# A change to a kernel

A Trainium2 kernel in raw Bass. Each change is traced through the code before it is run; then its result is given, and at the end why.

## The inputs

From the reference program:

~~~python
D_MODEL = 1024
BATCH = 1
SEQ = 512
DEPTH = 1
NSA_HEADS = 8
NSA_KV_GROUPS = 2
NSA_HEAD_DIM = 64
CMP_BLOCK = 32
CMP_STRIDE = 16
CMP_HIDDEN = 128
SEL_BLOCK = 64
SEL_TOPK = 8
WINDOW = 512
Q_BLOCK = 128
GLA_HEADS = 4
GLA_DK = 64
GLA_DV = 128
GLA_CHUNK = 64
GLA_LOWRANK = 16
GLA_TAU = 16.0
D_FF = 2816
EPS = 1e-6
NEG_INF = -1e30
FORCE = 1e9
NSA_Q_W = NSA_HEADS * NSA_HEAD_DIM
NSA_KV_W = NSA_KV_GROUPS * NSA_HEAD_DIM
GLA_K_W = GLA_HEADS * GLA_DK
GLA_V_W = GLA_HEADS * GLA_DV
D_MIX = NSA_Q_W + GLA_V_W
IN_SPLITS = (NSA_Q_W, NSA_KV_W, NSA_KV_W, NSA_KV_W, NSA_KV_W, NSA_KV_W, NSA_KV_W, NSA_HEADS * 3, GLA_K_W, GLA_K_W, GLA_V_W, GLA_V_W, GLA_LOWRANK)
D_IN_PROJ = sum(IN_SPLITS)
D_POOL = D_MODEL
POOL_GROUPS = 4
POOL_GROUP_DIM = D_POOL // POOL_GROUPS
POOL_WINDOWS = (2, 4, 8, 16)
D_MLSTM = D_MODEL
MLSTM_HEADS = 4
HEAD_DIM = D_MLSTM // MLSTM_HEADS
N_DIRS = 2
CONV_WIDTH = 5
CHUNK = 128
N_BRANCHES = 2
NEG_INIT = -1e30
_drawn_inputs = setup_inputs
def setup_inputs(seed=0):
    out = dict(first_inputs(seed))
    for name, value in second_inputs(seed + 1).items():
        if name != "x":
            out[name + "_2"] = value
    return out
def setup_inputs(seed=0):
    import zlib
    import numpy as np
    out = dict(_drawn_inputs(seed))
    spreads = {}
    factors = {'ffn1_norm': 3.915,
     'nsa_pe_k': 64.0,
     'nsa_pe_v': 32.961,
     'gla_norm': 21.793,
     'ffn2_norm': 5.996,
     'conv_qk_b_2': 8.0,
     'b_igate_2': 51.494,
     'nsa_w1_k': 5.354,
     'nsa_w2_k': 5.082}
    for name, (base, spread) in spreads.items():
        noise = np.random.default_rng([zlib.crc32(name.encode()), seed]).standard_normal(out[name].shape)
        drawn = base * np.exp(spread * noise) if base else spread * noise
        out[name] = __import__('jax').numpy.asarray(drawn.astype(out[name].dtype))
    for name, factor in factors.items():
        out[name] = (out[name] * factor).astype(out[name].dtype)
    return out
~~~

## The kernel

This version passes the check below. Parts that the changes do not touch are left out, as marked.

~~~python
from contextlib import ExitStack
import concourse.bass as bass
import numpy as np
from concourse import mybir
F32 = mybir.dt.float32
F32R = mybir.dt.float32r
I32 = mybir.dt.int32
ALU = mybir.AluOpType
ACT = mybir.ActivationFunctionType
AX = mybir.AxisListType
P = 128
T = 512
D = 1024
DC = D // P
TT = T // P
FF = 2816
FT = FF // P
EPS = 1e-6
NEG = -1e30
NH, NG, DH = 8, 2, 64
HPG = NH // NG
# ... lines 22 to 24 left out
GH, GDK, GDV, GC = 4, 64, 128, 64
LOWR = 16
MH, MD, MC = 4, 256, 128
NCH = T // MC
VW = MD + 1
# ... lines 30 to 32 left out
MT_KC, MT_VC, MT_GATE, MT_GK, MT_GQ, MT_Q, MT_VS, MT_VW, MT_KS, MT_KW, MT_GR, MT_GV = (
    0, 1, 2, 3, 5, 7, 11, 12, 13, 14, 15, 19)
MTILES = 23
def kept(t):
    return t if t < MT_Q else t - HPG
RING = 3
POOL_ADDS = 4
PV_BANK = 4
HALF_BANK, ADD_BANK = 5, 7
O_AT = 2 * P
GO_BANKS = (6, 7, 5, 6)
LIN_SLOTS = 3
# ... lines 45 to 65 left out
for _name, _width in (("ident", P), ("ones", P), ("eps", 1), ("one", 1), ("dist", T), ("keep", T),
                      ("gmask", P), ("cvalid", TT * NC32), ("slope", NH), ("upper", P), ("lower", P),
# ... lines 68 to 71 left out
FIRST_CONST = CONSTS["dist"][0]
PARAMS = {}
_at = 0
for _name, _width in (("g_ffn1", DC), ("g_mix", DC), ("g_ffn2", DC), ("g_final", DC), ("g_pre", DC),
                      ("g_post", DC), ("b_a", 2), ("g_gla", 1), ("pool_scale", DC), ("conv_w", 16 * CONV),
                      ("conv_b", 16), ("g_mlstm", DC), ("b_merge", 2 * DC), ("b_if", 1), ("pe", 32),
                      ("w2", 2 * DH), ("w_a2", GH * GDK)):
# ... lines 79 to 83 left out
        self.engine, self.sem, self.n, self.offset = engine, sem, 0, 0
# ... lines 85 to 93 left out
def build(nc, dram, out):
    with ExitStack() as ctx:
        def sb(name, shape, dt=F32, scope=ctx):
            return scope.enter_context(nc.sbuf_tensor(name, shape, dt))
        def sem(name):
            return ctx.enter_context(nc.semaphore(name))
        ps = ctx.enter_context(nc.psum_tensor("ps", [P, 8, T], F32))
# ... lines 101 to 112 left out
        g_col = sb("g_col", [P, GH * TT])
# ... lines 114 to 116 left out
        def c_(name):
            at, width = CONSTS[name]
            return const[:, at:at + width]
# ... lines 120 to 122 left out
        ident, ones = c_("ident"), c_("ones")
# ... lines 124 to 134 left out
        queries = sb("queries", [P, HPG, T], F32, own)
        own.close()
        o_hi = sb("o_hi", [P, HPG, T], F32R, mixer)
# ... lines 138 to 140 left out
        o_lo = sb("o_lo", [P, HPG, T], F32R, mixer)
# ... lines 142 to 144 left out
        pc_t = sb("pc_t", [P, NH, T], F32, mixer)
        third_t = pc_t[:, 4:4 + NG, :]
        gel_four, pc_t = pc_t[:, NG, 0:NG * HPG * NC32].rearrange("p (g n) -> p g n", g=NG), pc_t[:, 0:NG, :]
        own = ExitStack()
        gtmp = sb("gtmp", [P, 8, T], F32, own)
        own.close()
# ... lines 151 to 157 stand in the diff
        gel = sb("gel", [P, 2, NG * NC32], F32, mixer)
        kc_t = sb("kc_t", [P, NC32], F32, mixer)
# ... lines 160 to 165 stand in the diff
        state = sb("state", [P, 2, 2, GDV], F32, mixer)
        mixer.close()
        second = ExitStack()
        n_hi = sb("n_hi", [P, DC, T], F32R, second)
        n_lo = sb("n_lo", [P, DC, T], F32R, second)
# ... lines 171 to 206 left out
        prob = scr[:, 0:2 * RING, :]
# ... lines 208 to 213 left out
        o_tok = proj[:, kept(MT_GV):kept(MT_GV) + GH, :]
        square_junk = scr[:, 2 * RING, :]
        gated_v = proj[:, kept(MT_GR):kept(MT_GR) + GH, :]
# ... lines 217 to 235 left out
        bias_done = sem("bias_done")
        score_ready, neg_done, exp_done = sem("score_ready"), sem("neg_done"), sem("exp_done")
        prob_done, turn_ready, prob_t_done = sem("prob_done"), sem("turn_ready"), sem("prob_t_done")
        pv_done, oc_done = sem("pv_done"), sem("oc_done")
        o_hi_done, o_lo_done = sem("o_hi_done"), sem("o_lo_done")
        z_ready, gln_done, b_done, eb_done = sem("z_ready"), sem("gln_done"), sem("b_done"), sem("eb_done")
        kst_diff, kst_exp, kst_done = sem("kst_diff"), sem("kst_exp"), sem("kst_done")
        kst_turned, gv_turned = sem("kst_turned"), sem("gv_turned")
# ... lines 244 to 251 stand in the diff
        w_hi_done, w_lo_done = sem("w_hi_done"), sem("w_lo_done")
        unit_done = sem("unit_done")
        small_in = sem("small_in")
        x_in = [sem(f"x_in{c}") for c in range(DC // 2)]
        sq_done = sem("sq_done")
# ... lines 257 to 275 left out
        BATCH_PARTS = [((0, 3),), ((0, 0), (0, 2)), ((0, 1), (1, 1)), ((1, 0), (1, 2)), ((1, 3),)]
        PER_J = len(BATCH_PARTS)
        NBATCH = HPG * PER_J
        def parts_of(n):
            at, found = 0, []
            for i, (b, qt) in enumerate(BATCH_PARTS[n % PER_J]):
                w = (qt + 1) * P
                found.append((i, b, qt, at, w))
                at += w
            assert at == T
            return n // PER_J, found
        def parts_before(n):
            return sum(len(BATCH_PARTS[k % PER_J]) for k in range(n))
        def column(n, i, g):
            return 4 * (n % RING) + 2 * i + g
        HEADS_OF = [(h, h // 2, h % 2) for h in range(GH)]
# ... lines 292 to 337 left out
        NM_BANKS, IN_BANKS = (7, 3), (4, 5)
# ... lines 339 to 378 left out
        def _(pool):
# ... lines 380 to 383 left out
            def tails(first, end):
                if first % 2:
                    tail(first, 1)
                    first += 1
                with pool.Fori(first // 2, end // 2) as i:
                    for slot in range(2):
                        tail(2 * i + slot, slot)
# ... lines 391 to 397 stand in the diff
                nc.gpsimd.tensor_tensor(own, own, g_col[:, tt * GH:(tt + 1) * GH].unsqueeze(2).to_broadcast([P, GH, GDV]), ALU.mult
                                        ).then_inc(go_scaled, 1)
            for h in range(GH):
                pool.wait_ge(go_hi, h + 1)
                nc.gpsimd.tensor_tensor(h_lo[:, 4 + h, :], gated_v[:, h, :], h_hi[:, 4 + h, :].bitcast(F32), ALU.subtract
                                        ).then_inc(go_lo, 1)
            tails(U_MIXOUT + 2, NUNITS)
            for n in range(POOL_ADDS):
                pool.wait_ge(sum_done, n + 1)
                nc.gpsimd.tensor_tensor(sum_piece(n), sum_piece(n), x_piece(n), ALU.add).then_inc(x_out_pool, 1)
        @block.tensor
        def _(pe):
# ... lines 410 to 478 left out
            def ffn(u0, n, norm_of):
                def pair(i, first=False):
                    for f in range(2):
                        pe.wait_ge(hid_done, FT * n + 2 * i + f + 1)
                        for m in range(2):
# ... lines 484 to 492 left out
                            elif first and (f, m) == (1, 0):
# ... lines 494 to 532 left out
            def project():
                for u in range(MTILES):
# ... lines 535 to 539 left out
                    elif u == 2:
                        row_of_roots(1)
                    elif u == 3:
                        decay_arguments()
                    elif u == 4:
                        turn_gates()
                    elif u == 6:
                        compress(0)
                    elif u == 7:
                        compress(1)
                    elif u == 10:
                        compressed_heads()
                    elif u == 11:
                        turn_state_keys()
                    elif u == 12:
                        compressed_scores()
                    elif u == 13:
                        turn_values()
                    elif u == 17:
                        turn_compressed()
                    elif u == 20:
# ... lines 561 to 564 left out
                    elif u == 21:
                        scores(1)
                        turn_linear_values(1)
            def decay_arguments():
                pe.wait_ge(proj_done, 2 + MT_GATE + 1)
                r = slice(32, 32 + LOWR)
# ... lines 571 to 573 left out
            def turn_gates():
                for tt in range(TT):
                    at = slice(tt * P, (tt + 1) * P)
# ... lines 577 to 604 left out
            def compressed_scores():
                pe.wait_ge(proj_done, 2 + MT_Q + HPG)
# ... lines 607 to 637 left out
            def scores(n):
                j, parts = parts_of(n)
                for i, b, qt, at, w in parts:
                    for g in range(NG):
                        r = slice(g * DH, (g + 1) * DH)
                        if n >= 1 and i == 0:
                            pe.wait_ge(neg_done, 2 * parts_before(n) - 1 + g)
# ... lines 645 to 647 left out
            def attention():
                def turn(n):
                    for g in range(NG):
                        pe.wait_ge(prob_done, 2 * parts_before(n + 1) - 1 + g)
# ... lines 652 to 657 left out
                def values(n):
                    j, parts = parts_of(n)
# ... lines 660 to 677 left out
                def linear_scores(tt):
                    tok = slice(tt * P, (tt + 1) * P)
                    if tt == 0:
                        pe.wait_ge(gv_copied, GH)
                    else:
                        pe.wait_ge(o_copied, tt)
# ... lines 684 to 705 left out
                def linear_inter(n):
                    if n:
# ... lines 708 to 714 left out
                        mm.then_inc(a_used, 1)
                def linear_turn(tt):
                    pe.wait_ge(go_scaled, tt + 1)
# ... lines 718 to 964 left out
            to_stream(U_MIXOUT, 2, Joined(o_hi, h_hi), Joined(o_lo, h_lo),
                      lambda k: (o_lo_done, k + 2) if k < HPG else (go_lo, k - HPG + 1))
# ... lines 967 to 980 left out
        def _(act):
# ... lines 982 to 986 left out
            def load_root():
                nc.scalar.activation(spare[:, :], c_("one"), ACT.Sqrt)
            def load_exponential():
                nc.scalar.activation(spare[:, :], c_("one"), ACT.Exp)
            def squares(n, lo, hi):
                for c in range(lo, hi):
# ... lines 993 to 996 left out
                    nc.scalar.activation(scr[:, c, :], x[:, c, :], ACT.Square).then_inc(sq_done, 1)
            def raw_head(n, c, gain):
# ... lines 999 to 1002 left out
                nc.scalar.activation(h_hi[:, c, :], x[:, c, :], ACT.Copy, scale=weight(gain, c)).then_inc(raw_hi_done, 1)
            def root(n):
                act.wait_ge(ssq_done, n + 1)
                nc.scalar.activation(r_col[:, :], ps[:, 0, 0:TT], ACT.Sqrt, scale=1.0 / D, bias=c_("eps")).then_inc(rms_done, 1)
# ... lines 1007 to 1009 left out
            def root_of_both():
                act.wait_ge(ssq_done, 4)
                nc.scalar.activation(x_col[:, :], ps[:, 5, 0:TT], ACT.Sqrt, scale=1.0 / D, bias=c_("eps")).then_inc(rms_done, 1)
                act.wait_ge(mean_done, 1)
                nc.scalar.activation(r_col[:, :], g_col[:, 0:TT], ACT.Sqrt, scale=1.0 / D, bias=c_("eps")).then_inc(rms_done, 1)
# ... lines 1015 to 1057 left out
            def project():
# ... lines 1059 to 1061 left out
                def take(u):
# ... lines 1063 to 1065 left out
                    elif u == 2:
                        root_row(1)
                    elif MT_GR < u <= MT_GR + GH:
# ... lines 1069 to 1072 left out
                for u in range(MTILES):
# ... lines 1074 to 1076 left out
                    elif u == 4:
                        decay_arguments()
                    elif u == 5:
                        logarithms()
                    elif u in (6, 7):
                        decays(u - 6)
                    elif u == 8:
# ... lines 1084 to 1086 left out
                    elif u == 9:
# ... lines 1088 to 1092 left out
                        for g in range(NG):
                            own = gel[:, 1, g * NCMP:g * NCMP + NC32].unsqueeze(1).to_broadcast([P, HPG, NC32])
                            nc.scalar.activation(gel_four[:, g, :].rearrange("p (j n) -> p j n", j=HPG), own, ACT.Copy
                                                 ).then_inc(gel_done, 1)
                    elif u == 14:
# ... lines 1098 to 1100 left out
                    elif u == 18:
                        act.wait_ge(cmp_pe, 6)
                        nc.scalar.activation(pc_t[:, 1, :], ps[:, 5, :], ACT.Copy).then_inc(pct_done[1], 1)
                    elif u == 20:
                        load_exponential()
                        exponent(0)
                    elif u == 21:
# ... lines 1108 to 1110 left out
            def linear_values(h):
                act.wait_ge(gv_turned, h + 1)
                nc.scalar.activation(gv_tok[:, :, h * GDV:(h + 1) * GDV],
# ... lines 1114 to 1122 left out
            def decay_arguments():
                for m in range(2):
                    act.wait_ge(z_ready, m + 1)
                    nc.scalar.activation(gtmp[:, 4 * m, :], ps[:, 6 + m, :], ACT.Identity, bias=p_("b_a", m, m + 1))
                    link(nc.scalar.activation(gtmp[:, 4 * m + 1, :], ps[:, 6 + m, :], ACT.Abs, bias=p_("b_a", m, m + 1)))
            def logarithms():
                for m in range(2):
                    link(nc.scalar.activation(gtmp[:, 4 * m + 2, :], gtmp[:, 4 * m + 1, :], ACT.Exp, scale=-1.0))
                for m in range(2):
                    nc.scalar.activation(gtmp[:, 4 * m + 1, :], gtmp[:, 4 * m + 2, :], ACT.Ln, bias=c_("one")
                                         ).then_inc(gln_done, 1)
            def decays(m):
                b = gtmp[:, 4 * m + 3, :]
                act.wait_ge(b_done, m + 1)
                nc.scalar.activation(decay[:, m, :], b, ACT.Exp, scale=1.0 / 16).then_inc(eb_done, 1)
                nc.scalar.activation(gtmp[:, 4 * m + 1, :], b, ACT.Exp, scale=-1.0 / 16).then_inc(eb_done, 1)
                act.wait_ge(kst_diff, m + 1)
                nc.scalar.activation(gtmp[:, 4 * m + 2, :], gtmp[:, 4 * m + 2, :], ACT.Exp,
                                     scale=1.0 / 16).then_inc(kst_exp, 1)
            def exponent(n):
                for i, b, qt, at, w in parts_of(n)[1]:
                    for g in range(NG):
                        own, col = prob[:, 2 * (n % RING) + g, at:at + w], column(n, i, g)
                        act.wait_ge(neg_done, 2 * (parts_before(n) + i) + g + 1)
                        nc.scalar.activation(own, own, ACT.Exp, scale=-1.0, bias=nmax[:, col:col + 1],
                                             accum_out=psum_l[:, col:col + 1]).then_inc(exp_done, 1)
            def attention():
                def copy(n):
                    if n >= 3:
                        act.wait_ge(pv_done, n - 2)
                    for g in range(NG):
                        act.wait_ge(turn_ready, 2 * n + g + 1)
                        nc.scalar.activation(turned(n, g), ps[:, 2 + g, :], ACT.Copy).then_inc(prob_t_done, 1)
                def head_of(j):
# ... lines 1157 to 1171 stand in the diff
                for n in range(NBATCH):
                    if n == 0:
                        linear_values(2)
# ... lines 1175 to 1187 stand in the diff
                load_root()
                for h in range(2, GH):
                    linear_head(h)
                head_of(HPG - 1)
            def to_stream(u0, n, gain):
                for c in range(DC - 1):
                    head(unit(u0 + c + 2))
                    if c < HPG:
# ... lines 1196 to 1198 left out
                for c in range(HPG, DC):
# ... lines 1200 to 1202 left out
            def take_values(half):
                act.wait_ge(unit_done, U_VALUES[half] + V_UNITS)
                for tt in range(TT):
                    nc.scalar.activation(values_out_of(tt, half), ps[:, tt, :].rearrange("p (h d) -> p h d", h=2), ACT.Copy,
                                         scale=r_col[:, tt:tt + 1]).then_inc(values_out, 1)
# ... lines 1208 to 1230 left out
            def scale_x(c):
                nc.scalar.activation(x[:, c, :], x[:, c, :], ACT.Copy, scale=p_("g_final", c, c + 1)).then_inc(xg_done, 1)
            def gate_logarithms():
                act.wait_ge(gates_out, 1)
                z, bif = rows_of[3], p_("b_if")
                nc.scalar.activation(rows_of[0], z, ACT.Identity, bias=bif)
                link(nc.scalar.activation(rows_of[1], z, ACT.Abs, bias=bif))
                link(nc.scalar.activation(rows_of[2], rows_of[1], ACT.Exp, scale=-1.0))
                nc.scalar.activation(rows_of[1], rows_of[2], ACT.Ln, bias=c_("one")).then_inc(row_l, 1)
# ... lines 1240 to 1248 left out
            def mlstm(h, units=True, core=True):
# ... lines 1250 to 1255 left out
                def activate(j):
# ... lines 1257 to 1261 left out
                    nc.scalar.activation(qk[:, j, :], scr[:, 2 + j % 2, :], ACT.Silu, bias=p_("conv_b")[:, src]
                                         ).then_inc(qk_done, 1)
                def centre(j):
# ... lines 1265 to 1268 left out
                    nc.scalar.activation(scr[:, 2 + j % 2, :], ps[:, head_bank(j, core), :], ACT.Copy,
                                         scale=p_("conv_w")[:, bass.ds(at, 1)])
                def project(j):
# ... lines 1272 to 1277 left out
                    elif j < 6:
# ... lines 1279 to 1286 left out
                def squared():
                    act.wait_ge(num_done, 8 * p + 8)
                    act.wait_ge(num_ready, 8 * p + 8)
                    for c in range(NCH):
                        nc.scalar.activation(sq_junk[:, c, :], h_tok[:, c, :], ACT.Square, accum_out=ssq[:, c:c + 1]
                                             ).then_inc(hsq_done, 1)
                def root():
                    act.wait_ge(hsq_done, NCH * p + NCH)
                    nc.scalar.activation(r_col[:, :], ssq[:, :], ACT.Sqrt, scale=1.0 / MD, bias=c_("eps")
# ... lines 1296 to 1302 left out
                for j in range(HEAD_UNITS + 1):
# ... lines 1304 to 1312 left out
                    for i in () if units else GATE_B_AT_ACT[j]:
# ... lines 1314 to 1317 left out
                        nc.scalar.activation(merged[:, i, :], ps[:, i % 2, :], ACT.Sigmoid,
                                             bias=p_("b_merge", DC + i, DC + i + 1)).then_inc(ev_done, 1)
# ... lines 1320 to 1323 left out
            def merge_a():
                with act.Fori(0, DC // 2) as i:
                    for j in range(2):
# ... lines 1327 to 1329 left out
                        nc.scalar.activation(gate[:, j, :], ps[:, 4 + 2 * j, :], ACT.Sigmoid,
                                             bias=p_("b_merge")[:, bass.ds(2 * i + j, 1)]).then_inc(mg_sig, 1)
# ... lines 1332 to 1335 left out
            def pooled():
# ... lines 1337 to 1341 left out
                for j in range(DC):
# ... lines 1343 to 1352 left out
                    for tt in range(TT):
                        at = slice(tt * P, (tt + 1) * P)
                        ins = nc.scalar.activation(x[:, j, at], ps[:, 4 + j % 4, at], ACT.Copy, scale=x_col[:, tt:tt + 1])
                    ins.then_inc(xt_done, 1)
# ... lines 1357 to 1368 left out
            def output():
# ... lines 1370 to 1372 left out
                for tt in range(TT - 1):
                    act.wait_ge(out_done, tt + 1)
                    nc.scalar.activation(merged[:, 2 * (tt % 2):2 * (tt % 2) + 2, :], ps[:, 2 * tt:2 * tt + 2, :], ACT.Square,
                                         accum_out=g_col[:, tt:tt + 1]).then_inc(osq_done, 1)
# ... lines 1377 to 1379 left out
                for half in range(2):
                    act.wait_ge(out_done, TT + half)
                    nc.scalar.activation(merged[:, 2 + half, :], ps[:, 2 * TT - 2 + half, :], ACT.Square,
                                         accum_out=g_col[:, TT - 1 + half:TT + half]).then_inc(osq_done, 1)
                    act.wait_ge(osq_done, TT + half)
                    if half == 0:
                        nc.scalar.activation(g_col[:, TT - 1:TT], g_col[:, TT - 1:TT], ACT.Identity, scale=1.0 / D,
                                             bias=c_("eps")).then_inc(half_done, 1)
# ... lines 1388 to 1398 left out
            for c in range(DC):
# ... lines 1400 to 1403 left out
                elif c == 6:
# ... lines 1405 to 1425 left out
        def _(dve):
# ... lines 1427 to 1431 left out
            def add_square(n, c):
                dve.wait_ge(sq_done, DC * n + c + 1)
                if n == 3:
                    if c == 1:
                        chain.link(nc.vector.tensor_scalar(r_row[:, :], scr[:, 0, :], g_square[:, 0:1], None, ALU.mult))
                    chain.link(nc.vector.scalar_tensor_tensor(r_row[:, :], scr[:, c, :], g_square[:, c:c + 1], r_row[:, :],
                                                              ALU.mult, ALU.add))
                ins = nc.vector.tensor_tensor(scr[:, 0, :], scr[:, 0, :], scr[:, c, :], ALU.add)
                if c < DC - 1:
                    chain.link(ins)
                else:
                    ins.then_inc(sqsum_done, 1)
            def inverse(n):
                dve.wait_ge(rms_done, n + 1)
                nc.vector.reciprocal(r_col[:, :], r_col[:, :]).then_inc(rstd_done, 1)
            def inverse_of_both():
                dve.wait_ge(rms_done, 4)
                mean = g_col[:, 0:TT]
                chain.link(nc.vector.reciprocal(x_col[:, :], x_col[:, :]))
# ... lines 1451 to 1453 left out
                chain.link(nc.vector.reciprocal(r_col[:, :], r_col[:, :]))
                nc.vector.tensor_tensor(r_col[:, :], r_col[:, :], x_col[:, :], ALU.mult).then_inc(rstd_done, 1)
            def ffn(u0, n, norm_of, gain):
# ... lines 1457 to 1476 left out
                for half in range(2):
                    for d in range(4 * half, 4 * half + 4):
# ... lines 1479 to 1482 left out
                        nc.vector.scalar_tensor_tensor(x[:, d, :], ps[:, d, :], 0.5, x[:, d, :],
                                                       ALU.mult, ALU.add).then_inc(x_done, 1)
# ... lines 1485 to 1490 left out
            def take(first, end):
                for u in range(first, end):
                    dve.wait_ge(unit_done, U_PROJ + u + 1)
                    if MT_GQ <= u < MT_Q + HPG:
                        dst = queries[:, u - MT_Q, :] if u >= MT_Q else tile_(u)
                        ins = nc.vector.scalar_tensor_tensor(dst, ps[:, project_bank(u), :], DH ** -0.5, r_row[:, :],
                                                             ALU.mult, ALU.mult)
                    else:
                        ins = nc.vector.tensor_tensor(tile_(u), ps[:, project_bank(u), :], r_row[:, :], ALU.mult)
                    ins.then_inc(proj_done, 1)
            def beside_projections():
# ... lines 1502 to 1509 left out
                for s in range(2):
                    for half in range(2):
                        r = slice(half * DH, (half + 1) * DH)
                        for part in range(2):
# ... lines 1514 to 1516 left out
                            ins = nc.vector.tensor_tensor(rows[r, s, part * 8:part * 8 + 8, :, :], src,
                                                          pos.to_broadcast([DH, 8, NG, NCMP]), ALU.add)
                    ins.then_inc(rows_done, 1)
                take(5, 7)
                for m in range(2):
# ... lines 1522 to 1524 left out
                    nc.vector.tensor_tensor_scan(s[3], c_("keep"), s[2], 0.0, ALU.mult, ALU.add).then_inc(b_done, 1)
# ... lines 1526 to 1556 left out
                for g in range(NG):
                    hs = slice(g * HPG, (g + 1) * HPG)
                    psc = ps[:, 6 + g, :].rearrange("p (q h n) -> p q h n", q=TT, h=HPG)
                    ins = nc.vector.tensor_tensor(c_score[:, :, hs, :], psc, cb[:, :, hs, :], ALU.add)
                chain.link(ins)
# ... lines 1562 to 1564 left out
                chain.link(nc.vector.tensor_reduce(c_max[:, :], sc3, AX.X, ALU.max))
                nc.vector.tensor_tensor(sc3, sc3, rep_(c_max[:, :]), ALU.subtract).then_inc(cexp_ready, 1)
# ... lines 1567 to 1574 left out
                chain.link(nc.vector.tensor_reduce(c_sum[:, :], sc3, AX.X, ALU.add))
                chain.link(nc.vector.reciprocal(c_max[:, :], c_sum[:, :]))
                g0 = gate_tok[:, :, :].rearrange("p q (h b) -> p (q h) b", b=3)[:, :, 0]
                chain.link(nc.vector.tensor_tensor(c_sum[:, :], c_max[:, :], g0, ALU.mult))
                valid = c_("cvalid").rearrange("p (q n) -> p q n", q=TT).unsqueeze(2).to_broadcast([P, TT, NH, NC32])
                chain.link(nc.vector.tensor_tensor(c_score, c_score, valid, ALU.mult))
                nc.vector.tensor_tensor(sc3, sc3, rep_(c_sum[:, :]), ALU.mult).then_inc(cprob_done, 1)
                take(15, 19)
                dve.wait_ge(cmp_pe, 5)
                nc.vector.tensor_copy(pc_t[:, 0, :], ps[:, 4, :]).then_inc(pct_done[0], 1)
                take(19, 21)
                biases(0)
# ... lines 1587 to 1601 stand in the diff
                            dve.wait_ge(score_ready, 2 * parts_before(n + 1) - 1 + g)
# ... lines 1603 to 1609 stand in the diff
                    j, parts = parts_of(n)
                    sums = psum_l[:, column(n, 0, 0):column(n, 0, 0) + 2 * len(parts)]
                    dve.wait_ge(exp_done, 2 * parts_before(n + 1))
                    nc.vector.reciprocal(sums, sums).then_inc(rl_done, 1)
                    dve.wait_ge(rl_done, n + 1)
                    for i, b, qt, at, w in parts:
                        for g in range(NG):
                            h, col = j + HPG * g, column(n, i, g)
                            own = prob[:, 2 * (n % RING) + g, at:at + w]
                            nc.vector.tensor_scalar(own, own, psum_l[:, col:col + 1],
                                                    gate_tok[:, qt, 3 * h + b + 1:3 * h + b + 2], ALU.mult, ALU.mult
# ... lines 1621 to 1625 left out
                def linear_mask(tt):
# ... lines 1627 to 1629 left out
                    nc.vector.copy_predicated(intra[:, :, :, :],
                                              c_("gmask").bitcast(I32).unsqueeze(1).unsqueeze(1).to_broadcast([P, 2, 2, P]),
                                              ps[:, HALF_BANK:HALF_BANK + 2, 0:O_AT].rearrange("p e (m t) -> p e m t", m=2)).then_inc(a_done, 1)
                def linear_state(n):
# ... lines 1634 to 1636 left out
                    if n >= 2:
                        dve.wait_ge(a_used, n - 1)
                    for m in range(2):
                        at = n % 2 * 2 * GDV + m * GDV
                        new, add = state[:, m, (n + 1) % 2, :], ps[:, ADD_BANK, at:at + GDV]
                        if n == 0:
                            ins = nc.vector.tensor_copy(new, add)
                        else:
                            end = n * GC + GC - 1
                            ins = nc.vector.scalar_tensor_tensor(new, state[:, m, n % 2, :], decay[:, m, end:end + 1], add,
# ... lines 1647 to 1653 stand in the diff
                    dve.wait_ge(go_turned, tt + 1)
                    dve.wait_ge(gr_done, GH)
                    own = gated_v[:, :, tt * P:(tt + 1) * P]
                    nc.vector.scalar_tensor_tensor(own, ps[:, GO_BANKS[tt], :].rearrange("p (h t) -> p h t", h=GH), p_("g_gla"), own,
                                                   ALU.mult, ALU.mult).then_inc(go_done, 1)
                def linear(n):
                    tt, step = (n - 1) // LIN_SLOTS, (n - 1) % LIN_SLOTS
                    if 1 <= n <= TT * LIN_SLOTS:
                        if step == 0:
                            linear_mask(tt)
                        elif step == 1:
                            if tt:
                                linear_state(2 * tt - 1)
# ... lines 1667 to 1675 stand in the diff
                for n in range(NBATCH):
                    finish(n)
                    if n == 0:
                        take(22, 23)
# ... lines 1680 to 1688 stand in the diff
                for c in range(DC):
                    dve.wait_ge(unit_done, u0 + c + 1)
                    nc.vector.tensor_tensor(x[:, c, :], ps[:, 2 + c % 2, :], x[:, c, :], ALU.add).then_inc(x_done, 1)
                    if c < HPG:
                        raw_tail(n, c, gain)
                    if 1 <= c < DC - 1:
                        add_square(n, c)
                for c in range(HPG, DC):
# ... lines 1697 to 1722 left out
            def gates():
                fwd, bwd = slice(0, 32), slice(32, 64)
# ... lines 1725 to 1730 left out
                nc.vector.tensor_tensor_scan(b[fwd], keep[fwd], lf[fwd], 0.0, ALU.mult, ALU.add)
                chain.link(nc.vector.tensor_tensor_scan(b[bwd, ::-1], keep[bwd, ::-1], lf[bwd, ::-1], 0.0,
                                                        ALU.mult, ALU.add))
                chain.link(nc.vector.tensor_tensor(a[0:64], z[0:64], b[0:64], ALU.subtract))
                nc.vector.tensor_tensor_scan(cm[fwd], reset[fwd], a[fwd], NEG, ALU.add, ALU.max)
                chain.link(nc.vector.tensor_tensor_scan(cm[bwd, ::-1], reset[bwd, ::-1], a[bwd, ::-1], NEG,
                                                        ALU.add, ALU.max))
            def row_ends():
                fwd, bwd = slice(0, 32), slice(32, 64)
# ... lines 1740 to 1745 left out
                for s in range(NCH):
                    one = slice(s, s + 1)
                    chain.link(nc.vector.tensor_tensor(ma[:, one], cl[:, one], mb[:, one], ALU.max))
                    if s + 1 < NCH:
                        chain.link(nc.vector.tensor_tensor(mb[:, s + 1:s + 2], bl[:, one], ma[:, one], ALU.add))
# ... lines 1751 to 1755 left out
                for r in (fwd, bwd):
                    ins = nc.vector.tensor_tensor(chunks(raw_m, r), chunks(cm, r), spread(mb, r), ALU.max)
                chain.link(ins)
# ... lines 1759 to 1761 left out
                chain.link(nc.vector.tensor_tensor(raw_f, b[0:64], raw_m, ALU.add))
# ... lines 1763 to 1774 left out
            def mlstm(h, units=True, core=True):
                p = h - 1
                def convolve(j):
# ... lines 1778 to 1780 left out
                    for k in (0, 1, 3, 4):
                        tap, w = qk_pad[:, j % 2, k:k + T], p_("conv_w")[:, bass.ds(at + k, 1)]
                        ins = nc.vector.scalar_tensor_tensor(acc, tap, w, acc, ALU.mult, ALU.add)
                        if k < CONV - 1:
                            chain.link(ins)
                    ins.then_inc(conv_done, 1)
# ... lines 1787 to 1797 left out
                def keys():
                    for d in range(2):
                        ins = nc.vector.tensor_tensor(sel[:, d, :], ident[:, bass.ds(p + 32 * d, 1)].to_broadcast([P, P]),
                                                      ident[:, bass.ds(p + 32 * d + 64, 1)].to_broadcast([P, P]), ALU.add)
                    ins.then_inc(sel_done, 1)
# ... lines 1803 to 1809 left out
                def decays(d):
                    dve.wait_ge(nm_ready, 2 * p + d + 1)
                    for c in range(NCH):
                        at = slice(c * MC, (c + 1) * MC)
                        ins = nc.vector.scalar_tensor_tensor(d_mat[:, d, at], ps[:, NM_BANKS[d], at], a_tok[:, c, bass.ds(p + 32 * d, 1)],
                                                             c_(("upper", "lower")[d]), ALU.add, ALU.add)
                    ins.then_inc(dlog_done, 1)
                    dve.wait_ge(in_ready, 2 * p + d + 1)
                    for e in range(2):
                        ins = nc.vector.scalar_tensor_tensor(q_sc[:, d, e, :], qk[:, e, :], MD ** -0.5, ps[:, IN_BANKS[d], :],
                                                             ALU.mult, ALU.mult)
                    ins.then_inc(qs_done, 1)
# ... lines 1822 to 1827 left out
                def step(n):
                    s, d = STEPS[n]
                    c = chunk_of(s, d)
                    if s < NCH - 1:
# ... lines 1832 to 1835 left out
                        for e in range(2):
                            new, add = c_state[:, d, e, :], ps[:, add_bank(n) + e, 0:VW]
                            if s == 0:
                                ins = nc.vector.tensor_copy(new, add)
                            else:
                                at = bass.ds(p * NCH + d * MH * NCH + s, 1)
                                ins = nc.vector.scalar_tensor_tensor(new, new, keep_bc[:, at], add, ALU.mult, ALU.add)
                        ins.then_inc(c_done, 1)
# ... lines 1844 to 1847 left out
                    chain.link(nc.vector.reciprocal(den[:, d:d + 1], den[:, d:d + 1]))
# ... lines 1849 to 1851 left out
                    else:
                        nc.vector.scalar_tensor_tensor(h_tok[:, c, :], num, rden, h_tok[:, c, :], ALU.mult, ALU.add
                                                       ).then_inc(num_done, 1)
                def roots():
                    dve.wait_ge(hrms_done, p + 1)
                    nc.vector.reciprocal(r_col[:, :], r_col[:, :]).then_inc(hrstd_done, 1)
# ... lines 1858 to 1875 left out
                def run(needed, *parts):
                    for part, *arg in parts if needed else ():
# ... lines 1878 to 1905 left out
            def merge_a():
                with dve.Fori(0, DC // 2) as i:
                    chain.enter(i, 2)
                    for j in range(2):
# ... lines 1910 to 1914 left out
                        nc.vector.tensor_tensor(m, m, gate[:, j, :], ALU.add).then_inc(mg_done, 1)
# ... lines 1916 to 2000 left out
def constants():
    c = np.zeros((P, CONST_COLS), np.float32)
    def put(name, value):
        at, width = CONSTS[name]
# ... lines 2005 to 2010 left out
    dist = p[:, None] - (np.arange(T)[None, :] - (T - P))
# ... lines 2012 to 2078 left out
        at, width = PARAMS[name]
# ... lines 2080 to 2117 left out
~~~

## The check

Each version is built for the chip and then run in the instruction-level simulator with its race detector on. The run must end, and the outputs must be finite and agree with the reference within bounds. A version can fail by a data race, a semaphore race, a deadlock, NaN or inf, wrong values, a read of memory that it has not written, or a refusal by the build. The simulator fills memory that was never written with NaN and refuses most reads of bytes that still belong to an earlier tile.

## Change 1, to the kernel above

~~~diff
--- before.py
+++ after.py
@@ -151,7 +151,7 @@
         prob_t = sb("prob_t", [P, 4, T], F32, mixer)
         bias = sb("bias", [P, NG, T], F32, mixer)
         beyond = sb("beyond", [P, 2, T], F32, mixer)
-        nmax, psum_l = beyond[:, 0, 0:4 * RING], beyond[:, 1, 0:4 * RING]
+        biases_of = [bias, beyond]
         proj = sb("proj", [P, MTILES - HPG, T], F32, mixer)
         v_tok = sb("v_tok", [P, TT, 2, NG * DH], F32, mixer)
         gate_tok = sb("gate_tok", [P, TT, 3 * NH], F32, mixer)
@@ -160,6 +160,7 @@
         vc_tok = sb("vc_tok", [P, NG, DH], F32, mixer)
         c_max = sb("c_max", [P, TT * NH], F32, mixer)
         c_sum = sb("c_sum", [P, TT * NH], F32, mixer)
+        nmax, psum_l = c_max[:, 0:4 * RING], c_sum[:, 0:4 * RING]
         decay = sb("decay", [P, 2, T], F32, mixer)
         gv_tok = sb("gv_tok", [P, TT, GH * GDV], F32, mixer)
         intra = sb("intra", [P, 2, 2, P], F32, mixer)
@@ -244,8 +245,8 @@
         kst_copied, gv_copied = sem("kst_copied"), sem("gv_copied")
         a_ready, a_done, a_used, i_used = sem("a_ready"), sem("a_done"), sem("a_used"), sem("i_used")
         add_ready, state_done = sem("add_ready"), sem("state_done")
-        gsq_done, grms_done = sem("gsq_done"), sem("grms_done")
-        grstd_done, o_copied, go_scaled = sem("grstd_done"), sem("o_copied"), sem("go_scaled")
+        gsq_done, root_step = sem("gsq_done"), sem("root_step")
+        o_copied, go_scaled = sem("o_copied"), sem("go_scaled")
         rl_done = sem("rl_done")
         go_turned, go_done, go_hi, go_lo = sem("go_turned"), sem("go_done"), sem("go_hi"), sem("go_lo")
         raw_full = [sem("raw_full0"), sem("raw_full1")]
@@ -391,7 +392,20 @@
                 if end % 2:
                     tail(end - 1, 0)
             tails(U_FFN1, U_MIXOUT + 2)
-            pool.wait_ge(grstd_done, 1)
+            v, t, y = c_sum[:, 16:32], c_max[:, 16:32], g_col[:, :]
+            pool.wait_ge(gsq_done, GH * TT)
+            nc.gpsimd.tensor_scalar(v, y, 1.0 / GDV, EPS, ALU.mult, ALU.add).then_inc(root_step, 1)
+            pool.wait_ge(root_step, 1)
+            nc.gpsimd.tensor_scalar(y, v, -0.5, None, ALU.pow).then_inc(root_step, 1)
+            pool.wait_ge(root_step, 2)
+            nc.gpsimd.tensor_tensor(t, y, y, ALU.mult).then_inc(root_step, 1)
+            pool.wait_ge(root_step, 3)
+            nc.gpsimd.tensor_tensor(t, t, v, ALU.mult).then_inc(root_step, 1)
+            pool.wait_ge(root_step, 4)
+            nc.gpsimd.tensor_scalar(t, t, -0.5, 1.5, ALU.mult, ALU.add).then_inc(root_step, 1)
+            pool.wait_ge(root_step, 5)
+            nc.gpsimd.tensor_tensor(y, y, t, ALU.mult).then_inc(root_step, 1)
+            pool.wait_ge(root_step, 6)
             for tt in range(TT):
                 own = o_tok[:, tt, :].rearrange("p (h d) -> p h d", h=GH)
                 pool.wait_ge(o_copied, tt + 1)
@@ -1157,15 +1171,11 @@
                     act.wait_ge(oc_done, j + 1)
                     nc.scalar.activation(o_hi[:, j, :], ps[:, PV_BANK, :], ACT.Copy).then_inc(o_hi_done, 1)
                 def linear_squares(tt):
-                    act.wait_ge(a_used, 2 * tt + 1)
-                    for h, m, half in HEADS_OF:
-                        k, at = 2 * half + m, O_AT + m * P
-                        nc.scalar.activation(square_junk[:, k * P:(k + 1) * P], ps[:, HALF_BANK + half, at:at + P], ACT.Square,
+                    act.wait_ge(o_copied, tt + 1)
+                    for k in range(GH):
+                        at = slice(k * P, (k + 1) * P)
+                        nc.scalar.activation(square_junk[:, at], o_tok[:, tt, at], ACT.Square,
                                              accum_out=g_col[:, tt * GH + k:tt * GH + k + 1]).then_inc(gsq_done, 1)
-                def linear_root():
-                    act.wait_ge(gsq_done, GH * TT)
-                    nc.scalar.activation(g_col[:, :], g_col[:, :], ACT.Sqrt, scale=1.0 / GDV, bias=c_("eps")
-                                         ).then_inc(grms_done, 1)
                 def linear_head(h):
                     act.wait_ge(go_done, TT)
                     nc.scalar.activation(h_hi[:, 4 + h, :], gated_v[:, h, :], ACT.Copy).then_inc(go_hi, 1)
@@ -1175,13 +1185,11 @@
                         linear_values(3)
                     if n + 2 < NBATCH:
                         exponent(n + 2)
-                    if n and n % LIN_SLOTS == 0 and n <= TT * LIN_SLOTS:
-                        linear_squares(n // LIN_SLOTS - 1)
                     copy(n)
                     if n % PER_J == 1 and n > 1:
                         head_of(n // PER_J - 1)
-                    if n == TT * LIN_SLOTS + 1:
-                        linear_root()
+                    if n and n % LIN_SLOTS == 0 and n <= TT * LIN_SLOTS:
+                        linear_squares(n // LIN_SLOTS - 1)
                     if n == NBATCH - 1:
                         linear_head(0)
                         linear_head(1)
@@ -1587,15 +1595,18 @@
                 negative(0)
                 take(21, 22)
             def biases(j):
-                if j:
-                    dve.wait_ge(neg_done, 2 * parts_before(PER_J * j))
+                if j >= 2:
+                    dve.wait_ge(neg_done, 2 * parts_before(PER_J * (j - 1)))
                 for g in range(NG):
                     h = j + HPG * g
-                    ins = nc.vector.tensor_scalar(bias[:, g, :], c_("dist"), c_("slope")[:, h:h + 1], None, ALU.mult)
+                    ins = nc.vector.tensor_scalar(biases_of[j % 2][:, g, :], c_("dist"), c_("slope")[:, h:h + 1], None,
+                                                  ALU.mult)
                 ins.then_inc(bias_done, 1)
-                dve.wait_ge(bias_done, j + 1)
             def negative(n):
-                for i, b, qt, at, w in parts_of(n)[1]:
+                j, parts = parts_of(n)
+                if n % PER_J == 0:
+                    dve.wait_ge(bias_done, j + 1)
+                for i, b, qt, at, w in parts:
                     for g in range(NG):
                         col = column(n, i, g)
                         if i == 0:
@@ -1603,7 +1614,7 @@
                         if n >= RING and i == 0:
                             dve.wait_ge(turn_ready, 2 * (n - RING) + g + 1)
                         nc.vector.tensor_tensor_reduce(prob[:, 2 * (n % RING) + g, at:at + w], ps[:, g, at:at + w],
-                                                       bias[:, g, T - w:T], -1.0, 3.0e38, ALU.add, ALU.min,
+                                                       biases_of[j % 2][:, g, T - w:T], -1.0, 3.0e38, ALU.add, ALU.min,
                                                        nmax[:, col:col + 1]).then_inc(neg_done, 1)
             def attention():
                 def finish(n):
@@ -1647,7 +1658,7 @@
                                                                  ALU.mult, ALU.add)
                     ins.then_inc(state_done, 1)
                 def linear_copy(tt):
-                    dve.wait_ge(gsq_done, GH * (tt + 1))
+                    dve.wait_ge(a_used, 2 * tt + 1)
                     nc.vector.tensor_copy(o_tok[:, tt, :].rearrange("p (e d) -> p e d", e=2),
                                           ps[:, HALF_BANK:HALF_BANK + 2, O_AT:T]).then_inc(o_copied, 1)
                 def linear_out(tt):
@@ -1667,9 +1678,6 @@
                             linear_state(2 * tt)
                         else:
                             linear_copy(tt)
-                    elif n == TT * LIN_SLOTS + 2:
-                        dve.wait_ge(grms_done, 1)
-                        nc.vector.reciprocal(g_col[:, :], g_col[:, :]).then_inc(grstd_done, 1)
                     elif GO_SLOT <= n < GO_SLOT + TT:
                         linear_out(n - GO_SLOT)
                 negative(1)
@@ -1680,9 +1688,9 @@
                     if n % PER_J == 2 and n > 2:
                         tail_of(n // PER_J - 1)
                     if n + 2 < NBATCH:
-                        if (n + 2) % PER_J == 0:
-                            biases((n + 2) // PER_J)
                         negative(n + 2)
+                    if n % PER_J == 1 and n // PER_J < HPG - 1:
+                        biases(n // PER_J + 1)
                     linear(n)
                 tail_of(HPG - 1)
             def to_stream(u0, n, gain):
~~~

### Trace

1. Hunks in order.
 - Allocation: `nmax`, `psum_l` leave `beyond`; `biases_of = [bias, beyond]`.
 - `nmax`, `psum_l` become `c_max[:, 0:12]` and `c_sum[:, 0:12]`.
 - Semaphores: `grms_done`, `grstd_done` go, `root_step` comes.
 - Pool: six operations on `g_col`, `c_sum[:, 16:32]`, `c_max[:, 16:32]`.
 - ACT: `linear_squares` reads `o_tok` instead of banks 5 and 6, and waits on `o_copied`; `linear_root` goes; squares move after `copy(n)` and `head_of`.
 - DVE: `biases` alternates buffers, and its wait moves into `negative`.
 - DVE: `linear_copy` waits on `a_used`; the reciprocal slot goes; `biases` is called at `n % PER_J == 1`.

2. What did `beyond` hold outside its first 12 columns? `gtmp` is [P, 8, T], and its stack `own` is closed just before `prob_t` (4 T), `bias` (2 T) and `beyond` (2 T) are allocated. That is 8 T, so `beyond` plausibly lies on `gtmp[:, 6:8]`, the m=1 slots 2 and 3. ACT last uses these in `decays(1)`: `b = gtmp[:, 7, :]` and the Exp in `gtmp[:, 6, :]`. The key products and `turn_state_keys` come at u about 6 to 11, with some lines left out. The matching m=0 slots, `gtmp[:, 2:4]`, lie under `prob_t`, which the copies of `turned(n, g)` overwrite in early attention. The first full write of `beyond` is `biases(1)` in attention trip n=1, after score batches that follow the u=11 and u=12 work on the PE. The printed lines show no later reader; any reader in left-out lines cannot be judged.

3. Are the new homes of `nmax` and `psum_l` free? `column` reaches 4*2+2+1 = 11, and both arrays have TT*NH = 32 columns. The last printed read of `c_max` is `tensor_tensor(c_sum, c_max, g0)`, linked. The last read of `c_sum` is the operation that increments `cprob_done`. `negative(0)` comes on DVE after `dve.wait_ge(cmp_pe, 5)`, for PE work on the compressed probabilities. ACT writes `psum_l` in `exponent(0)`, after `wait_ge(cmp_pe, 6)` and after `neg_done` from a DVE operation behind `dve.wait_ge(cmp_pe, 5)`. The first read of each column follows its `accum_out` or its reduce output. Reuse after three batches is still held by `turn_ready, 2 * (n - RING) + g + 1`.

4. Bias trips. BATCH_PARTS has 1, 2, 2, 2, 1 parts, 8 per j, so 16 `neg_done` per j.
 - j=0: `bias`, `negative(0)` waits for `bias_done` 1.
 - n=1: `negative(3)` is issued, then `biases(1)` writes `beyond`. At n=3 `negative(5)` waits for 2, already issued.
 - n=6: `negative(8)` is issued, then `biases(2)` waits for `neg_done` 16, all of batches 0 to 4, and overwrites `bias`. Batches 5 to 9 read `beyond`. At n=8 `negative(10)` waits for 3.
 - n=11: `biases(3)` waits for 32, batches 5 to 9 finished, and overwrites `beyond`. At n=13 `negative(15)` waits for 4.
 - n=16: 16 // 5 = 3 is not below 3, so no call.
 Does DVE ever wait for something it issues later? Each increment precedes its wait in its own order, and the write-before-read distance is covered by the semaphore, as the Trainium skill's VectorE page requires when it warns that DRAIN does not make same-engine read-after-write safe.

5. Does `a_used >= 2*tt+1` cover both chunks of a tile? `linear_state(n)` waits for `a_used >= n - 1` before overwriting slot (n+1)%2, the one chunk n-1 used, so chunk k appears to give count k and chunk 0 none (the `if n:` branch is partly left out). Then 2*tt+1 is the tile's second chunk. The removed squares read the same PSUM columns on the same threshold, so this is consistent.

6. PSUM reuse after the ACT reader goes. `linear_copy` reads banks 5 and 6, columns 256 to 511. The next `linear_scores(tt)` waits for `o_copied, tt`, which the copy increments. `linear_turn(tt)` writes banks 6, 7, 5, 6 only after `go_scaled`, which needs `gsq_done` 16, which needs all four `o_copied`. Bank 7's state reads precede `linear_copy(3)` on DVE. No bank pair is left unordered, and ACT no longer touches those two banks here.

7. Indices of the squares. Old k = 2*half + m came from bank 5+half at 256+m*128. The copy puts that at (e d), e = half, d = m*128, so column half*256 + m*128 = k*128. The new slice `k * P` is the same data, and `g_col` column tt*4+k is unchanged. The source is [P, 128] in SBUF, written under `o_copied`.

8. Deadlock through ACT? DVE `linear_copy(tt)` falls at n = 3tt+3: 3, 6, 9, 12. ACT waits for it in the same trip, after `exponent(n+2)` and `copy(n)`. DVE in that trip needs `exp_done` of batch n (ACT trip n-2), scores n+2, turns of n-1 and `a_used`, and at n=12 also ACT's `head_of(1)` of trip 11, for `tail_of(1)`. At n=6 ACT runs `head_of(0)` first, waiting for `oc_done`; the PE may need `o_copied` 1 from trip 3, already free of ACT. The ACT squares feed nothing but Pool. At the last trip, n=12, they give `gsq_done` 16, before trip n=13 where the old root stood. `GO_SLOT` is left out, but the new source is available no later in ACT order. No cycle appears.

9. Pool chain. `gsq_done` 16 orders all ACT writes of `g_col`. Then v = y/128+EPS; y = v^-0.5; t = y*y; t = t*v; t = 1.5-0.5t; y = y*t. Values 1 to 6 of `root_step` each come from one operation and each is waited on, including before the scaling. The skill's GPSIMD page warns that the cores need such waits for cross-partition reads; here lanes are private and the waits exist anyway. v is at least EPS, so the power is finite; the Newton step keeps 1/sqrt(v). All operands are [P, 16] fp32 in SBUF, so the PSUM ban is not touched. The Trainium skill does not say whether GpSimd takes `pow`; that stays a residual doubt.

10. Do columns 16:32 collide with the live 0:12? No overlap. DVE's compressed-softmax reads there are earlier, ordered through `o_copied` and `gsq_done`. Pool's rewrite of `o_tok` in place comes after all 16 squares, so ACT's new read is not overwritten; `square_junk` stays on ACT alone.

11. Removed waits: no printed line still names `grms_done` or `grstd_done`. The Sqrt table load is no longer needed mid-loop, and `load_root()` still stands after it.

12. Weighing: no fault was met. The riskiest new access is the full write of `beyond` by `biases(1)`, closed by its place behind the gate phase and, for later trips, by `dve.wait_ge(neg_done, 2 * parts_before(PER_J * (j - 1)))`. Second is `ALU.pow` on Pool. The forecast is that the version passes, with the left-out users of `gtmp` as the remaining risk.

Verdict before the run: it passes the check (chance of passing: 86 in 100).

### Result

The version was refused by the build.

~~~text
AssertionError: tensor_scalar on nc.gpsimd: op0=pow and op1=bypass must each be one of bypass, add, subtract, mult, max, min, is_equal, is_gt, is_ge, is_le, is_lt, the Pool engine's TENSOR_SCALAR op set (neuron-cc: NCC_IXCG966 "Instruction engine check failed (Pool)"; a bit-vector op pair is a Vector-engine-only form there, NCC_IBIR766). not_equal and the bit-vector ops run on nc.vector.tensor_scalar; divide, pow, mod and abs_max on neither engine's tensor_scalar
  line 2123, in kernel: build(nc, dram, out)
  line 379, in build: @block.gpsimd
  line 399, in _: nc.gpsimd.tensor_scalar(y, v, -0.5, None, ALU.pow).then_inc(root_step, 1)
~~~

## Trying a fix

The message names `nc.gpsimd.tensor_scalar(y, v, -0.5, None, ALU.pow)` and says `pow` is outside the Pool op set and runs on neither engine's `tensor_scalar`. Step 9 left this as a doubt. The change brought the line in to replace the ACT `Sqrt` and the DVE reciprocal. Moving it to `nc.vector` would be refused too. The single Newton step after it only refines a root and cannot supply one. A repair can form the start value from `mult` and `add` and then converge, still on Pool, so that ACT keeps no root in the loop. Taking the fp32 bits of `v` as an integer i, 1597463007 - i/2 is the bit pattern of 1/sqrt(v) within about 3.5%. Newton steps bring that to about 0.2%, then 5e-6, then fp32 rounding, so three are needed. No other printed line uses `pow`.

~~~diff
--- before.py
+++ after.py
@@ -397,14 +397,16 @@
             nc.gpsimd.tensor_scalar(v, y, 1.0 / GDV, EPS, ALU.mult, ALU.add).then_inc(root_step, 1)
             pool.wait_ge(root_step, 1)
-            nc.gpsimd.tensor_scalar(y, v, -0.5, None, ALU.pow).then_inc(root_step, 1)
-            pool.wait_ge(root_step, 2)
-            nc.gpsimd.tensor_tensor(t, y, y, ALU.mult).then_inc(root_step, 1)
-            pool.wait_ge(root_step, 3)
-            nc.gpsimd.tensor_tensor(t, t, v, ALU.mult).then_inc(root_step, 1)
-            pool.wait_ge(root_step, 4)
-            nc.gpsimd.tensor_scalar(t, t, -0.5, 1.5, ALU.mult, ALU.add).then_inc(root_step, 1)
-            pool.wait_ge(root_step, 5)
-            nc.gpsimd.tensor_tensor(y, y, t, ALU.mult).then_inc(root_step, 1)
-            pool.wait_ge(root_step, 6)
+            nc.gpsimd.tensor_scalar(y.bitcast(I32), v.bitcast(I32), -0.5, 1597463007.0, ALU.mult, ALU.add
+                                    ).then_inc(root_step, 1)
+            for k in range(3):
+                pool.wait_ge(root_step, 4 * k + 2)
+                nc.gpsimd.tensor_tensor(t, y, y, ALU.mult).then_inc(root_step, 1)
+                pool.wait_ge(root_step, 4 * k + 3)
+                nc.gpsimd.tensor_tensor(t, t, v, ALU.mult).then_inc(root_step, 1)
+                pool.wait_ge(root_step, 4 * k + 4)
+                nc.gpsimd.tensor_scalar(t, t, -0.5, 1.5, ALU.mult, ALU.add).then_inc(root_step, 1)
+                pool.wait_ge(root_step, 4 * k + 5)
+                nc.gpsimd.tensor_tensor(y, y, t, ALU.mult).then_inc(root_step, 1)
+            pool.wait_ge(root_step, 14)
             for tt in range(TT):
                 own = o_tok[:, tt, :].rearrange("p (h d) -> p h d", h=GH)
~~~

Only `mult` and `add` remain on Pool, so the named refusal goes. `root_step` ends at 1 + 1 + 3 * 4 = 14, and every operation waits for its predecessor. The integer result stays below 2^31; fp32 rounding moves it by at most a few hundred units, which only disturbs the guess. The new risk is the int32 view: the build may refuse it or convert differently. The refusal also hid the rest of change 1, including the full writes of `beyond`. Chance of passing: 77 in 100.

The patched version passed the check.

The run confirms that the build takes the int32 view and that the results stay within bounds; the patched version was not run on a chip. The patch cures the fault for the check and gives up no part of the change. Pool now issues 14 root operations, not 6. The sentence that only `mult` and `add` remain on Pool holds for the root operations alone: the `h_lo` line still uses `ALU.subtract`, in a `tensor_tensor`. Nor must a repair use just those two, since the set in the message is wider. Restoring the `ACT.Sqrt` and the DVE reciprocal is another place to mend, but takes the root back off Pool. No hunk was tested alone, so the moved biases are not proven separately.

## Why change 1 failed

The deciding rule comes from the build's message: an engine's `tensor_scalar` takes only the operations of that engine's set, whatever the shapes, addresses or waits. The `None` is harmless, and op1, which the call leaves out, is `bypass`, which is in the set. Before the change an `ACT.Sqrt` activation and `nc.vector.reciprocal` formed the inverse root, so no power operation was asked of any engine.

On a chip. The build refuses this version, so no program exists and nothing reaches a chip.

The trace in hindsight. Step 9 went wrong. It took "the power is finite" from the value of `v`, checked dtype and memory, and left the operation itself as a "residual doubt". Step 12 ranked that doubt second and still forecast a pass at 86. What was assumed is that an `ALU` member is accepted by any engine's `tensor_scalar`.

The code could only raise the odds. In the printed kernel the inverse roots of `r_col` and `x_col`, like the removed `g_col` pair, are an `ACT.Sqrt` followed by `nc.vector.reciprocal`. No printed line before the change uses `ALU.pow`, and the printed Pool arithmetic there is `tensor_tensor` with `mult`, `subtract` or `add`. The change brought in the first printed uses of both `nc.gpsimd.tensor_scalar` and `ALU.pow`. Their meeting in one line was the riskiest new item and outranked the write of `beyond`. The patched version keeps `nc.gpsimd.tensor_scalar` with `mult` and `add` and passes.

The counts of steps 4 and 8 stand on recount: 8 parts and 16 `neg_done` per j, waits of 16 and 32, and copies at n = 3, 6, 9, 12.

To carry over. When a change gives an engine an instruction with an ALU operation, check that operation against the engine's op set for that instruction, apart from operand dtype and memory. An ALU operation that no printed line gives to that engine should weigh heavily in the forecast.
